# A change to a kernel

A Trainium2 kernel in Tile for eight cores. Each change is traced through the code before it is run; then its result is given, and at the end why.

## The inputs

From the reference program:

~~~python
D_MODEL = 1024
BATCH = 1
SEQ = 512
DEPTH = 2
N_MIXERS = 2
N_A_LAYERS = (DEPTH + N_MIXERS - 1) // N_MIXERS
N_B_LAYERS = DEPTH // N_MIXERS
A_HEADS = D_MODEL // 128
A_DHEAD = D_MODEL // (2 * A_HEADS)
A_VDIM = 2 * A_DHEAD
Q_BLOCK = 128
R_HEADS = max(4, D_MODEL // 256)
R_DK = D_MODEL // R_HEADS
R_DV = 2 * R_DK
CHUNK = 128
D_FF = 4 * D_MODEL
PLE_DIM = 256
EPS = 1e-6
kernel_name = "hybrid_diffattn_retnet_sqrelu_ple"
_drawn_inputs = setup_float32
def setup_float32(seed: int = 0) -> dict:
    key = jax.random.key(0)
    ks = jax.random.split(key, 24)
    f32 = jnp.float32
    def nrm(k, shape, scale):
        return jax.random.normal(k, shape, f32) * scale
    def gain(k, shape):
        return 1.0 + 0.02 * jax.random.normal(k, shape, f32)
    return {
        "x": nrm(ks[0], (BATCH, SEQ, D_MODEL), 1.0),
        "p": nrm(ks[1], (DEPTH, BATCH, SEQ, PLE_DIM), 1.0),
        "norm_mix": gain(ks[2], (DEPTH, D_MODEL)),
        "norm_mlp": gain(ks[3], (DEPTH, D_MODEL)),
        "norm_pe": gain(ks[4], (DEPTH, D_MODEL)),
        "a_w_qkv": nrm(ks[5], (N_A_LAYERS, D_MODEL, 3 * D_MODEL), D_MODEL ** -0.5),
        "a_w_o": nrm(ks[6], (N_A_LAYERS, A_HEADS * A_VDIM, D_MODEL), (A_HEADS * A_VDIM) ** -0.5),
        "a_g_q": gain(ks[7], (N_A_LAYERS, A_DHEAD)),
        "a_g_k": gain(ks[8], (N_A_LAYERS, A_DHEAD)),
        "a_lam_q1": nrm(ks[9], (N_A_LAYERS, A_DHEAD), 0.1),
        "a_lam_k1": nrm(ks[10], (N_A_LAYERS, A_DHEAD), 0.1),
        "a_lam_q2": nrm(ks[11], (N_A_LAYERS, A_DHEAD), 0.1),
        "a_lam_k2": nrm(ks[12], (N_A_LAYERS, A_DHEAD), 0.1),
        "a_g_sub": gain(ks[13], (N_A_LAYERS, A_VDIM)),
        "r_w_in": nrm(ks[14], (N_B_LAYERS, D_MODEL, 2 * R_HEADS * R_DK + 2 * R_HEADS * R_DV), D_MODEL ** -0.5),
        "r_w_out": nrm(ks[15], (N_B_LAYERS, R_HEADS * R_DV, D_MODEL), (R_HEADS * R_DV) ** -0.5),
        "r_g_gn": gain(ks[16], (N_B_LAYERS, R_DV)),
        "mlp_w1": nrm(ks[17], (DEPTH, D_MODEL, D_FF), D_MODEL ** -0.5),
        "mlp_w2": nrm(ks[18], (DEPTH, D_FF, D_MODEL), 0.5 * D_FF ** -0.5),
        "pe_w_up": nrm(ks[19], (DEPTH, PLE_DIM, D_MODEL), PLE_DIM ** -0.5),
        "pe_w_gate": nrm(ks[20], (DEPTH, D_MODEL, D_MODEL), D_MODEL ** -0.5),
    }
def setup_float32(seed=0):
    import zlib
    import numpy as np
    out = dict(_drawn_inputs(seed))
    spreads = {}
    factors = {'norm_mlp': 4.381,
     'norm_pe': 64.0,
     'a_g_q': 3.969,
     'a_g_k': 4.388,
     'a_lam_q1': 4.81,
     'a_lam_k1': 8.0,
     'a_g_sub': 3.858,
     'r_g_gn': 58.29,
     'a_lam_q2': 8.0,
     'a_lam_k2': 8.0}
    for name, (base, spread) in spreads.items():
        noise = np.random.default_rng([zlib.crc32(name.encode()), seed]).standard_normal(out[name].shape)
        drawn = base * np.exp(spread * noise) if base else spread * noise
        out[name] = __import__('jax').numpy.asarray(drawn.astype(out[name].dtype))
    for name, factor in factors.items():
        out[name] = (out[name] * factor).astype(out[name].dtype)
    return out
def setup_inputs():
    return {k: jnp.asarray(v).astype(jnp.bfloat16) for k, v in setup_float32(0).items()}
~~~

## The kernel

This version passes the check below. Parts that the changes do not touch are left out, as marked.

~~~python
import math
from contextlib import ExitStack
import concourse.bass as bass
from concourse import mybir
from concourse.masks import make_identity
AF = mybir.ActivationFunctionType
OP = mybir.AluOpType
BF = mybir.dt.bfloat16
F32 = mybir.dt.float32
F32R = mybir.dt.float32r
ALL = [list(range(8))]
EPS = 1e-6
# ... lines 13 to 18 left out
def kernel(tc, ins, outs):
# ... lines 20 to 29 left out
    ):
        def bank(dtype=F32, shape=(128, 512)):
            return pp.tile(list(shape), dtype, name="bk", tag="bk", bufs=7)
# ... lines 33 to 35 left out
        hp_ = ph.enter_context(tc.sbuf_pool(name="ph1", bufs=1))
        sp_pid = nc.sync.partition_id()
# ... lines 38 to 40 left out
        def wload(dst, src, after=None):
            d = nc.sync.dma_start(out=dst, in_=src)
            if after is not None:
                tc.add_manual_dep(d.ins, after.ins.name, SYNC, reason="weights load window")
# ... lines 45 to 48 left out
        scr = wp.tile([128, 8, 1024], BF, name="scr", tag="big", bufs=4)
        xt = [scr[:, t, :] for t in range(4)]
# ... lines 51 to 56 left out
        ident = cp.tile([128, 128], BF, name="ident")
# ... lines 58 to 78 left out
        hT = wp.tile([128, 8, 512], F32R, name="hT", tag="big", bufs=4)
        def rows(ap):
            return ap.rearrange("(k p) c -> p k c", p=128)
        def load_big(dst, src, nk, after=None):
            for k in range(0, nk, 2):
                wload(dst[:, k:k + 2, :], src[:, k:k + 2, :], after)
        def new_big(name):
            return wp.tile([128, 8, 1024], BF, name=name, tag="big", bufs=4)
        w1, w2, wg, wu = [None] * 2, [None] * 2, [None] * 2, [None] * 2
        def load_w1(i, after=None):
            w1[i] = wp.tile([128, 8, 512], BF, name=f"w1_{i}", tag="w1")
            load_big(w1[i], rows(ins["mlp_w1"][i]), 8, after)
        def load_w2(i, after=None):
            w2[i] = wp.tile([128, 4, 1024], BF, name=f"w2_{i}", tag="w2")
            load_big(w2[i], rows(ins["mlp_w2"][i]), 4, after)
        def load_wu(i, after=None):
            wu[i] = wp.tile([128, 2, 1024], BF, name=f"wu_{i}", tag="wu")
            load_big(wu[i], rows(ins["pe_w_up"][i]), 2, after)
        isrc = rows(ins["r_w_in"][0])
        osrc = rows(ins["r_w_out"][0])
        wo = new_big("wo")
        load_big(wo, rows(ins["a_w_o"][0]), 8)
        load_w1(0)
# ... lines 102 to 108 stand in the diff
        ones2 = cp.tile([128, 128], BF, name="ones2")
        nc.vector.memset(ones2[:], 0.0)
        nc.vector.memset(ones2[0:64, 0:64], 1.0)
        nc.vector.memset(ones2[64:128, 64:128], 1.0)
        zeros = cp.tile([128, 128], BF, name="zeros")
        nc.vector.memset(zeros[:], 0.0)
        onesr = cp.tile([1, 128], F32R, name="onesr")
        nc.vector.tensor_copy(onesr[:], ones[0:1, :])
        one11 = cp.tile([1, 1], F32, name="one11")
        nc.vector.memset(one11[:], 1.0)
        eps_t = cp.tile([128, 1], F32, name="eps_t")
        nc.vector.memset(eps_t[:], EPS)
        one_t = cp.tile([128, 1], F32, name="one_t")
# ... lines 122 to 142 stand in the diff
        xall = [[t[:, h] for h in range(4)] for t in xfull]
        xall.append(xall[0])
        oT = mp.tile([128, 512], BF, name="oT")
        oall = mp.tile([128, 8, 64], BF, name="oall")
        PIECES = [(0, 2), (2, 2), (4, 2), (6, 1), (7, 1)]
        part = [mp.tile([128, n, 512], BF, name=f"part{q}") for q, (_, n) in enumerate(PIECES)]
        rsb = [mp.tile([128, 8, n, 64], BF, name=f"rsb{q}") for q, (_, n) in enumerate(PIECES)]
# ... lines 150 to 156 left out
        shared = [t[:] for t in xfull] + [oall[:]] + [t[:] for t in rsb]
        shared += [rs_all[:], ssall[:], zall[0][:], zall[1][:]]
        nsem = 32
        with tc.collective(replica_groups=ALL, shared_outs=shared, sems=nsem) as cc:
# ... lines 161 to 166 left out
                s = free.pop()
                inc = cc.remote_dma_broadcast_einops(dst, src, remote_sem=s, rearrange=pat)
                cc.wait_inc(s, inc, acquire=[dst])
            def warm_pe(n):
                b = bank(F32, (128, 4, 128))
# ... lines 172 to 191 stand in the diff
            nc.vector.tensor_copy(gv0[:], gps[:])
            gmix = lambda i: gv0[:, i * 8:i * 8 + 8]
            gv = cp.tile([128, 64], F32, name="gv")
            gmlp = lambda i: gv[:, 16 + i * 8:24 + i * 8]
            gpe = lambda i: gv[:, 32 + i * 8:40 + i * 8]
            wf = [hp_.tile([128, 8, 128], F32R, name=f"wf{j}") for j in range(3)]
            def fold_qkv(j):
                nc.vector.tensor_tensor(out=wf[j][:], in0=wqkv[j],
                                        in1=gmix(0).unsqueeze(2).to_broadcast([128, 8, 128]), op=OP.mult)
            lprod = cp.tile([128, 2, 64], F32, name="lprod")
            lam4v = lam4[:].rearrange("p (a b) d -> p a b d", b=2)
            lsum = cp.tile([128, 2], F32, name="lsum")
            lexp = cp.tile([128, 2], F32, name="lexp")
            nlam = cp.tile([128, 1], F32, name="nlam")
            xln = kp.tile([128, 4], F32, name="xln")
            xrs = kp.tile([128, 4], F32, name="xrs")
            xms = kp.tile([128, 4], F32, name="xms")
            dms = hp_.tile([128, 4, 128], BF, name="dms")
            nc.scalar.activation(out=xln[:], in_=xss[:], func=AF.Ln, scale=1.0 / 1024, bias=eps_t[:, 0:1])
            nc.scalar.activation(out=xms[:], in_=xln[:], func=AF.Exp)
# ... lines 212 to 217 stand in the diff
            gsub = cp.tile([128, 1], F32, name="gsub")
            gq = cp.tile([128, 1], F32, name="gq")
            gk = gv[:, 50:51]
            def load_pT():
                pts = []
                for i in range(2):
                    pps = bank(BF, (128, 2, 64))
                    for k in range(2):
                        nc.tensor.transpose(pps[:, k, :], po[i][:, k * 128:(k + 1) * 128], ident[0:64, 0:64])
                    t = kp.tile([128, 2, 64], BF, name=f"pT{i}")
                    nc.vector.tensor_copy(t[:], pps[:])
                    pts.append(t)
                return pts
            def times_gain(res, g, name, sl=slice(0, 8)):
                t = kp.tile([128, 8, 64], F32, name=name, tag="xg", bufs=2)
                n = sl.stop - sl.start
                nc.gpsimd.tensor_tensor(out=t[:, sl, :], in0=res[:, sl, :],
                                        in1=g[:, sl].unsqueeze(2).to_broadcast([128, n, 64]), op=OP.mult)
                return t
            qps, sqs = [], []
            for j in range(2):
                ps = bank()
                for k in range(8):
                    nc.tensor.matmul(ps[:], wf[j][:, k, :], hT[:, k, :], start=k == 0, stop=k == 7)
                qps.append(ps)
                sq = sp.tile([128, 512], BF, name="sq")
                nc.scalar.activation(out=sq[:], in_=ps[:], func=AF.Square)
                sqs.append(sq)
            vps = bank(BF, (128, 64))
            nc.tensor.transpose(vps[:], vrow[:], ident[0:64, 0:64])
# ... lines 248 to 272 stand in the diff
            nc.vector.tensor_copy(lg[:], lgs[:, bass.ds(dve_pid, 1)])
            jrow = cp.tile([1, 896], F32R, name="jrow")
            for o, j in ((0, 256), (256, 384), (384, 0)):
                nc.vector.tensor_scalar(out=jrow[:, o:o + 512 - j], in0=io[:, j:512], scalar1=slope[0:1, 0:1], scalar2=None,
# ... lines 277 to 284 stand in the diff
            def v_transpose():
                vp = bank(F32, (128, 4, 128))
                for t in range(4):
                    nc.tensor.matmul(vp[:, t, :], vt[:, t * 128:(t + 1) * 128], identr[:], start=True, stop=True)
                return vp
            aT = hp_.tile([128, 4, 512], BF, name="aT")
            xres = kp.tile([128, 8, 64], F32, name="xres0", tag="xres", bufs=2)
            nc.vector.tensor_copy(xres[:], hT[:, :, bass.ds(dve_pid * 64, 64)])
            xg = times_gain(xres, gmlp(0), "xg0")
            nc.vector.scalar_tensor_tensor(out=nlam[:], in0=lexp[:, 1:2], scalar=-0.2, in1=lexp[:, 0:1],
                                           op0=OP.add, op1=OP.subtract)
            nms = hp_.tile([128, 8], F32, name="nms")
# ... lines 297 to 306 stand in the diff
                    o = 0
                    for qb in qbs:
# ... lines 309 to 314 stand in the diff
                    for c in range(2):
                        nc.tensor.matmul(pss[c][:, o:o + n], qk[0][c * 64:c * 64 + 64, qb * 128:(qb + 1) * 128],
                                         qk[1][c * 64:c * 64 + 64, 0:n], start=False, stop=True,
                                         skip_group_check=True)
                    o += n
                o = 0
                for qb in qbs:
                    n = (qb + 1) * 128
                    for c in range(2):
                        i = qb * 2 + c
                        nc.vector.reduce_max(nms[:, i:i + 1], pss[c][:, o:o + n], axis=mybir.AxisListType.X,
                                             negate=True)
                        e = hp_.tile([128, n], BF, name=f"e{i}")
                        nc.scalar.activation(out=e[:], in_=pss[c][:, o:o + n], func=AF.Exp, bias=nms[:, i:i + 1],
                                             accum_out=sums[:, i:i + 1])
                        es[i] = e
                    o += n
# ... lines 332 to 345 stand in the diff
                for kb in range(qb + 1):
# ... lines 347 to 357 stand in the diff
                                     aT[:, kb, qb * 128:(qb + 1) * 128], start=kb == 0, stop=kb == qb)
            def norm_o(po_, half):
                sq = sp.tile([128, 256], BF, name="sqh")
                nc.scalar.activation(out=sq[:], in_=po_[:], func=AF.Square)
                ss = bank(F32, (128, 256))
                nc.tensor.matmul(ss[:], ones[:], sq[:], start=True, stop=True)
                l = sp.tile([128, 256], F32, name="ol", bufs=1)
                nc.scalar.activation(out=l[:], in_=ss[:], func=AF.Ln, scale=1.0 / 128, bias=eps_t[:, 0:1])
                r = sp.tile([128, 256], F32, name="or_", bufs=1)
# ... lines 367 to 392 stand in the diff
            nc.gpsimd.affine_select(out=dtab[:], in_=dtab[:], pattern=[[1, 512]], compare_op=OP.is_ge,
                                    fill=0.0, base=0, channel_multiplier=-1)
            pT = load_pT()
            warm_pe(4)
            def project_out(nk, lhs, rhs, xres, xg, g, xb_t, ig, name, pre=None):
                banks = [bank(F32, (128, 2, 64)) for _ in range(4)]
                if pre is not None:
                    for q in range(4):
                        nc.tensor.matmul(banks[q][:].rearrange("p a b -> p (a b)"), zeros[:], ident[:],
                                         start=True, stop=False, skip_group_check=True)
                        for mm in range(2):
                            for j, k in enumerate(pre):
                                i = nc.tensor.matmul(banks[q][:, mm, :], lhs(k, q * 2 + mm), rhs(k),
                                                     start=False, stop=False, skip_group_check=True)
                nr = kp.tile([128, 8, 64], F32, name=name, tag="xres", bufs=2)
                ks = [k for k in range(nk) if pre is None or k not in pre]
                for q in range(4):
                    for mm in range(2):
                        m = q * 2 + mm
                        for j, k in enumerate(ks):
                            last = nc.tensor.matmul(banks[q][:, mm, :], lhs(k, m), rhs(k),
                                                    start=pre is None and j == 0, stop=j == len(ks) - 1,
                                                    skip_group_check=True)
                    for mm in range(2):
                        m = q * 2 + mm
                        nc.vector.scalar_tensor_tensor(out=xb_t[:, m, :], in0=banks[q][:, mm, :],
                                                       scalar=g[:, m:m + 1], in1=xg[:, m, :], op0=OP.mult, op1=OP.add)
                    gather(xall[ig][q], xb_t[:, 2 * q:2 * q + 2, :], "R p k t -> S p k R t")
                for q in range(4):
                    nc.vector.tensor_tensor(out=nr[:, 2 * q:2 * q + 2, :], in0=banks[q][:],
                                            in1=xres[:, 2 * q:2 * q + 2, :], op=OP.add)
                return nr, last
            def xk(i, k):
                return xall[i][k // 2][:, k % 2, :, :]
            def square(xr, sl, sq):
                nc.scalar.activation(out=sq[:, sl, :], in_=xr[:, sl, :], func=AF.Square)
            def own_logs(st, name):
                l = kp.tile([128, 64], F32, name=name, tag="ownl", bufs=2)
                nc.scalar.activation(out=l[:], in_=st[:], func=AF.Ln, scale=1.0 / 1024, bias=eps_t[:, 0:1])
                return l
            def stat_mm(st, sq, ks):
                for k in ks:
                    nc.tensor.matmul(st[:], ones[:], sq[:, k, :], start=k == 0, stop=k == 7)
            def up_proj(i, g):
                u = bank(F32, (128, 8, 64))
                for m in range(8):
                    for k in range(2):
# ... lines 440 to 446 stand in the diff
                nc.gpsimd.tensor_tensor(out=tg[:], in0=t[:], in1=g.unsqueeze(2).to_broadcast([128, 8, 64]), op=OP.mult)
                return t, tg
            def mlp_ple(i, ig, xres, gnext, xb_t, send, hook, warm):
                warm_pe(warm)
                sq = sp.tile([128, 8, 64], BF, name="sqo")
                square(xres, slice(0, 8), sq)
                hp = [bank() for _ in range(4)]
                for q in range(4):
                    for m in range(4):
                        for k in (2 * q, 2 * q + 1):
                            mm_ = nc.tensor.matmul(hp[m][:], w1[i][:, k, m * 128:(m + 1) * 128], xk(ig, k),
                                                   start=k == 0, stop=k == 7)
                    hook(q, mm_)
# ... lines 460 to 462 left out
                for m in range(4):
                    rl = hp_.tile([128, 512], F32 if m == 3 else BF, name=f"rl{m == 3}", bufs=1 if m == 3 else 2)
                    nc.scalar.activation(out=rl[:], in_=hp[m][:], func=AF.Relu)
                    h = hp_.tile([128, 512], BF, name=f"h{m}")
                    if m == 3:
                        nc.scalar.activation(out=h[:], in_=rl[:], func=AF.Square)
                    else:
                        nc.vector.scalar_tensor_tensor(out=h[:], in0=hp[m][:], scalar=0.0, in1=rl[:],
                                                       op0=OP.max, op1=OP.mult)
                    hh.append(h)
                l = own_logs(st, f"lm{i}")
                rs2 = kp.tile([128, 64], F32, name=f"rs2_{i}", tag="rs2")
                nc.scalar.activation(out=rs2[:], in_=l[:], func=AF.Exp, scale=-1.0)
# ... lines 476 to 481 stand in the diff
                def ffn_out(ms, fouter):
                    pss = [bank() for _ in ms]
                    for a, b in ([(f, j) for f in range(4) for j in range(len(ms))] if fouter else
                                 [(f, j) for j in range(len(ms)) for f in range(4)]):
                        nc.tensor.matmul(pss[b][:], w2[i][:, a, ms[b] * 128:(ms[b] + 1) * 128], hh[a][:],
                                         start=a == 0, stop=a == 3)
                    for j, m in enumerate(ms):
                        q = next(q for q, (m0, n) in enumerate(PIECES) if m0 <= m < m0 + n)
                        m0, n = PIECES[q]
                        if m % 2 == 0:
                            nc.scalar.copy(part[q][:, m - m0, :], pss[j][:])
                        else:
                            nc.vector.tensor_copy(part[q][:, m - m0, :], pss[j][:])
                        if m == m0 + n - 1:
                            scatter(rsb[q][:], part[q][:], "R p m (S t) -> S p R m t")
                sq2 = sp.tile([128, 8, 64], BF, name="sqo")
                state = {}
# ... lines 499 to 515 stand in the diff
                                                in1=gnext[:, sl].unsqueeze(2).to_broadcast([128, n, 64]), op=OP.mult)
                def gate_piece(q):
                    m0, n = PIECES[q]
                    if q == 0:
                        state["z"] = [bank(F32, (128, 4, 64)) for _ in range(2)]
                        state["st"] = stat_bank()
                        for h in range(2):
                            nc.tensor.matmul(state["z"][h][:].rearrange("p a b -> p (a b)"), zeros[:], hh[0][:, 0:256],
                                             start=True, stop=False, skip_group_check=True)
                    for m in range(8):
                        for k in range(m0, m0 + n):
                            nc.tensor.matmul(state["z"][m // 4][:, m % 4, :], wg[i][:, k, m * 128:(m + 1) * 128],
                                             nb[:, k, :], start=False, stop=k == 7, skip_group_check=True)
                    stat_mm(state["st"], sq2, range(m0, m0 + n))
                ffn_out([0, 1, 2], True)
                ffn_out([3], False)
                up, upg = up_proj(i, gnext)
# ... lines 533 to 551 stand in the diff
                base = nrg if gnext is not None else nr
                sgs = []
                def gate_fn(h):
                    sl = slice(2 * h, 2 * h + 2)
# ... lines 556 to 605 stand in the diff
            xres = mlp_ple(0, 0, xres, gmix(1), xb[1], send0, hook0, 3)
            warm_pe(8)
# ... lines 608 to 614 stand in the diff
                    for k in (2 * q, 2 * q + 1):
                        mm_ = nc.tensor.matmul(qps[c][:], win[:, k, c * 128:(c + 1) * 128], xk(1, k),
                                               start=k == 0, stop=k == 7)
                if q == 1:
                    st = stat_bank()
                    stat_mm(st, sq, range(8))
# ... lines 621 to 627 stand in the diff
            qkT = []
            for c in range(4):
                t = hp_.tile([128, 512], BF, name=f"rqk{c}")
                if c % 2:
                    nc.vector.tensor_copy(t[:], qps[c][:])
                else:
                    nc.scalar.copy(t[:], qps[c][:])
                qkT.append(t)
# ... lines 636 to 644 left out
            nc.vector.scalar_tensor_tensor(out=rcs[:], in0=rc0[:], scalar=1.0 / 16, in1=rc0[:], op0=OP.mult,
                                           op1=OP.mult)
            erl = hp_.tile([1, 512], F32, name="erl", tag="gc")
            nc.scalar.activation(out=erl[:], in_=rs_flat[0:1, :], func=AF.Ln)
# ... lines 649 to 651 left out
            def ret_gate(e):
# ... lines 653 to 661 left out
                sg = hp_.tile([128, 512], F32, name="gsg")
# ... lines 663 to 695 left out
            sqs = []
            for e in range(2):
# ... lines 698 to 702 left out
                nc.scalar.activation(out=sq[:], in_=ps[:], func=AF.Square)
                sqs.append(sq)
                nc.vector.scalar_tensor_tensor(out=zT[e][:], in0=ps[:], scalar=gv[:, 51 + e:52 + e], in1=g2[e][:],
                                               op0=OP.mult, op1=OP.mult)
                if e == 0:
                    scatter(zall[0][:], zT[0][:], "R p (S t) -> S p R t")
            for e in range(2):
                nc.tensor.matmul(rss[:], ones[:], sqs[e][:], start=False, stop=e == 1)
            nc.scalar.copy(ssT[:], rss[:])
            scatter(ssall[:], ssT[:], "R p (S t) -> S p R t")
            scatter(zall[1][:], zT[1][:], "R p (S t) -> S p R t")
            hs = hp_.tile([128, 4, 64], F32, name="hs")
            sv = ssall[:].rearrange("p (h b) t -> p h b t", b=2)
            nc.vector.tensor_tensor(out=hs[:], in0=sv[:, :, 0, :], in1=sv[:, :, 1, :], op=OP.add)
            hl = hp_.tile([128, 4, 64], F32, name="hl")
            nc.scalar.activation(out=hl[:], in_=hs[:], func=AF.Ln, scale=1.0 / 512)
            hf = hp_.tile([128, 4, 64], F32, name="hf")
            nc.scalar.activation(out=hf[:], in_=hl[:], func=AF.Exp, scale=-0.5)
            zn = [hp_.tile([128, 8, 64], BF, name=f"zn{e}") for e in range(2)]
            for e in range(2):
# ... lines 723 to 728 stand in the diff
            wg[1] = new_big("wg_1")
            def hook1(q, mm_):
                if q == 0:
                    load_w2(1, mm_)
                    load_wu(1, mm_)
                if q == 1:
                    load_big(wg[1], rows(ins["pe_w_gate"][1]), 8, mm_)
            yT = kp.tile([128, 8, 64], BF, name="yT")
            ydst = [xfull[1 - q // 2][0:64, (q % 2) * 2:(q % 2) * 2 + 2] for q in range(4)]
            def send1(h):
                for q in (h,):
                    yp = bank(BF, (64, 2, 128))
                    for k in range(2):
                        nc.tensor.transpose(yp[:, k, :], yT[:, q * 2 + k, :], ident[:])
                    nc.scalar.copy(yb[q], yp[:].rearrange("p a b -> p (a b)"))
# ... lines 744 to 746 left out
            mlp_ple(1, 2, xres, None, yT, send1, hook1, 3)
            ph.close()
        order.__exit__(None, None, None)
~~~

## The check

Each version is built for the chip and then run in the instruction-level simulator with its race detector on. The run must end, and the outputs must be finite and agree with the reference within bounds. A version can fail by a data race, a semaphore race, a deadlock, NaN or inf, wrong values, a read of memory that it has not written, or a refusal by the build. The simulator fills memory that was never written with NaN and refuses most reads of bytes that still belong to an earlier tile. Tile gives a tile its slot at its first write; tiles of one tag take their slots in the order in which the code first writes them, while other ready work may be reordered; a deadlock over slots is found when the kernel is built.

## Change 1, to the kernel above

~~~diff
--- before.py
+++ after.py
@@ -102,7 +102,7 @@
         load_w2(0)
         load_wu(0)
         wg[0] = new_big("wg_0")
-        load_big(wg[0], rows(ins["pe_w_gate"][0]), 4)
+        load_big(wg[0], rows(ins["pe_w_gate"][0]), 8)
         nc.scalar.preload_act_table_set("natural_log_exp_and_others")
         ones = cp.tile([128, 128], BF, name="ones")
         nc.vector.memset(ones[:], 1.0)
@@ -122,21 +122,6 @@
         nc.vector.memset(one_t[:], 1.0)
         leps = cp.tile([1, 1], F32, name="leps")
         nc.vector.memset(leps[:], math.log(256 * EPS))
-        slopes = cp.tile([128, 8], F32, name="slopes")
-        lgs = cp.tile([128, 8], F32, name="lgs")
-        for h in range(8):
-            nc.gpsimd.memset(slopes[:, h:h + 1], 2.0 ** (-(h + 1)))
-            nc.gpsimd.memset(lgs[:, h:h + 1], math.log(1.0 - 2.0 ** (-5 - h // 2)))
-        io = hp_.tile([1, 512], F32, name="io")
-        nc.gpsimd.iota(io[:], pattern=[[1, 512]], base=-511, channel_multiplier=0,
-                       allow_small_or_imprecise_dtypes=True)
-        cmask = cp.tile([128, 128], BF, name="cmask")
-        nc.gpsimd.memset(cmask[:], 0.0)
-        nc.gpsimd.affine_select(out=cmask[:], in_=cmask[:], pattern=[[-1, 128]], compare_op=OP.is_ge,
-                                fill=-1.0e30, base=0, channel_multiplier=1)
-        io2 = hp_.tile([128, 512], F32, name="io2")
-        nc.gpsimd.iota(io2[:], pattern=[[1, 512]], base=0, channel_multiplier=-1,
-                       allow_small_or_imprecise_dtypes=True)
         dtab = cp.tile([128, 512], F32, name="dtab")
         xb = [mp.tile([128, 8, 64], BF, name=f"xb{i}") for i in range(3)]
         xfull = [mp.tile([128, 4, 2, 8, 64], BF, name=f"xfull{i}") for i in range(2)]
@@ -172,20 +157,38 @@
                 for w in range(n):
                     nc.tensor.matmul(b[:], zeros[:], zeros[:].unsqueeze(1).to_broadcast([128, 4, 128]),
                                      start=w == 0, stop=w == n - 1)
-            warm_pe(6)
+            warm_pe(4)
             xss = kp.tile([128, 4], F32, name="xss")
             def square_x(t):
-                nc.scalar.activation(out=scr[:, 7, :], in_=xt[t], func=AF.Square, accum_out=xss[:, t:t + 1])
+                if t < 2:
+                    nc.gpsimd.scalar_tensor_tensor(out=part[0][:].rearrange("p a b -> p (a b)"), in0=xt[t], scalar=1.0,
+                                                   in1=xt[t], op0=OP.mult, op1=OP.mult, accum_out=xss[:, t:t + 1])
+                else:
+                    nc.scalar.activation(out=scr[:, 7, :], in_=xt[t], func=AF.Square, accum_out=xss[:, t:t + 1])
+            slopes = cp.tile([128, 8], F32, name="slopes")
+            lgs = cp.tile([128, 8], F32, name="lgs")
+            for h in range(8):
+                nc.gpsimd.memset(slopes[:, h:h + 1], 2.0 ** (-(h + 1)))
+                nc.gpsimd.memset(lgs[:, h:h + 1], math.log(1.0 - 2.0 ** (-5 - h // 2)))
+            io = hp_.tile([1, 512], F32, name="io")
+            nc.gpsimd.iota(io[:], pattern=[[1, 512]], base=-511, channel_multiplier=0,
+                           allow_small_or_imprecise_dtypes=True)
+            cmask = cp.tile([128, 128], BF, name="cmask")
+            nc.gpsimd.memset(cmask[:], 0.0)
+            nc.gpsimd.affine_select(out=cmask[:], in_=cmask[:], pattern=[[-1, 128]], compare_op=OP.is_ge,
+                                    fill=-1.0e30, base=0, channel_multiplier=1)
+            io2 = hp_.tile([128, 512], F32, name="io2")
+            nc.gpsimd.iota(io2[:], pattern=[[1, 512]], base=0, channel_multiplier=-1,
+                           allow_small_or_imprecise_dtypes=True)
             for t in range(4):
                 tp = bank(BF, (128, 8, 128))
                 for k in range(8):
                     nc.tensor.transpose(tp[:, k, :], xt[t][:, k * 128:(k + 1) * 128], ident[:])
                 nc.vector.tensor_copy(hT[:, 0:4, t * 128:(t + 1) * 128], tp[:, 0:4, :])
                 nc.scalar.copy(hT[:, 4:8, t * 128:(t + 1) * 128], tp[:, 4:8, :])
-                if t in (1, 2):
-                    square_x(t - 1)
-            square_x(2)
-            square_x(3)
+            for t in range(4):
+                square_x(t)
+            warm_pe(5)
             gps = bank(BF, (128, 16))
             nc.tensor.transpose(gps[:], vrow0[:], ident[0:16, 0:16])
             gv0 = cp.tile([128, 16], F32, name="gv0")
@@ -212,6 +215,15 @@
             nc.scalar.activation(out=xrs[:], in_=xln[:], func=AF.Exp, scale=-0.5)
             fold_qkv(0)
             fold_qkv(1)
+            fold_qkv(2)
+            win = new_big("win")
+            def load_win(j, after=None):
+                c0 = ((sp_pid >> 1) * 256, (sp_pid >> 1) * 256 + 1024, sp_pid * 256 + 4096, sp_pid * 256 + 2048)[j]
+                o = (0, 256, 768, 512)[j]
+                for k in (0, 4):
+                    wload(win[:, k:k + 4, o:o + 256], isrc[:, k:k + 4, bass.ds(c0, 256)], after)
+            load_win(0)
+            load_win(1)
             for t in range(4):
                 nc.vector.tensor_scalar(out=dms[:, t, :], in0=ident[:], scalar1=xms[:, t:t + 1], scalar2=64 * EPS,
                                         op0=OP.mult, op1=OP.mult)
@@ -248,25 +260,6 @@
             nc.vector.tensor_copy(gv[:], vps[:])
             nc.vector.tensor_scalar(out=gsub[:], in0=gv[:, 48:49], scalar1=0.8, scalar2=None, op0=OP.mult)
             nc.vector.tensor_scalar(out=gq[:], in0=gv[:, 49:50], scalar1=0.125, scalar2=None, op0=OP.mult)
-            fold_qkv(2)
-            vtp = bank()
-            qk = []
-            def vT_proj(ks):
-                for k in ks:
-                    nc.tensor.matmul(vtp[:], wf[2][:, k, :], hT[:, k, :], start=k == 0, stop=k == 7)
-            for j in range(2):
-                ss = bank()
-                nc.tensor.matmul(ss[:], ones[:], dms[:].rearrange("p a b -> p (a b)"), start=True, stop=False)
-                nc.tensor.matmul(ss[:], ones2[:], sqs[j][:], start=False, stop=True)
-                l = hp_.tile([128, 512], F32, name=f"qkl{j}", tag="qkl")
-                nc.scalar.activation(out=l[:], in_=ss[:], func=AF.Ln, scale=1.0 / 64)
-                r = hp_.tile([128, 512], F32, name=f"qkr{j}", tag="qkr")
-                nc.scalar.activation(out=r[:], in_=l[:], func=AF.Exp, scale=-0.5)
-                t = hp_.tile([128, 512], F32R, name=f"qk{j}")
-                nc.vector.scalar_tensor_tensor(out=t[:], in0=qps[j][:], scalar=gq[:, 0:1] if j == 0 else gk,
-                                               in1=r[:], op0=OP.mult, op1=OP.mult)
-                qk.append(t)
-            vT_proj(range(8))
             slope = cp.tile([128, 1], F32, name="slope")
             nc.vector.tensor_copy(slope[:], slopes[:, bass.ds(dve_pid, 1)])
             lg = cp.tile([128, 1], F32, name="lg")
@@ -277,8 +270,27 @@
                                         op0=OP.mult)
             nc.gpsimd.tensor_tensor(out=lprod[:], in0=lam4v[:, :, 0, :], in1=lam4v[:, :, 1, :], op=OP.mult)
             nc.vector.reduce_sum(lsum[:], lprod[:], axis=mybir.AxisListType.X)
+            vtp = bank()
+            qk = []
+            def vT_proj(ks):
+                for k in ks:
+                    nc.tensor.matmul(vtp[:], wf[2][:, k, :], hT[:, k, :], start=k == 0, stop=k == 7)
+            for j in range(2):
+                ss = bank()
+                nc.tensor.matmul(ss[:], ones[:], dms[:].rearrange("p a b -> p (a b)"), start=True, stop=False)
+                nc.tensor.matmul(ss[:], ones2[:], sqs[j][:], start=False, stop=True)
+                vT_proj(range(4 * j, 4 * j + 4))
+                l = hp_.tile([128, 512], F32, name=f"qkl{j}", tag="qkl")
+                nc.scalar.activation(out=l[:], in_=ss[:], func=AF.Ln, scale=1.0 / 64)
+                r = hp_.tile([128, 512], F32, name=f"qkr{j}", tag="qkr")
+                nc.scalar.activation(out=r[:], in_=l[:], func=AF.Exp, scale=-0.5)
+                t = hp_.tile([128, 512], F32R, name=f"qk{j}")
+                nc.vector.scalar_tensor_tensor(out=t[:], in0=qps[j][:], scalar=gq[:, 0:1] if j == 0 else gk,
+                                               in1=r[:], op0=OP.mult, op1=OP.mult)
+                qk.append(t)
             nc.scalar.activation(out=lexp[:], in_=lsum[:], func=AF.Exp)
             vt = hp_.tile([128, 512], F32R, name="vt")
+            nc.scalar.copy(vt[:], vtp[:])
             identr = hp_.tile([128, 128], F32R, name="identr")
             nc.gpsimd.tensor_copy(identr[:], ident[:])
             v = hp_.tile([128, 4, 128], BF, name="v")
@@ -297,10 +309,11 @@
             sums = hp_.tile([128, 8], F32, name="sums")
             rc = hp_.tile([128, 8], F32, name="rc")
             es, dg = {}, {}
-            def scores(qbs):
+            pre = {}
+            def score_bias(qbs):
                 w = sum((qb + 1) * 128 for qb in qbs)
                 o0 = 0 if len(qbs) == 2 else 384 + 512 - w
-                pss = [bank() for _ in range(2)]
+                pss = pre[qbs[0]] = [bank() for _ in range(2)]
                 for c in range(2):
                     nc.tensor.matmul(pss[c][:, 0:w], onesr[:], jrow[:, o0:o0 + w], start=True, stop=False,
                                      skip_group_check=True)
@@ -309,6 +322,8 @@
                         o += (qb + 1) * 128
                         nc.tensor.matmul(pss[c][:, o - 128:o], ident[:], cmask[:], start=False, stop=False,
                                          skip_group_check=True)
+            def scores(qbs):
+                pss = pre[qbs[0]]
                 o = 0
                 for qb in qbs:
                     n = (qb + 1) * 128
@@ -332,14 +347,15 @@
             def diags(qb, n):
                 i = qb * 2
                 nc.vector.reciprocal(out=rc[:, i:i + n], in_=sums[:, i:i + n])
+                nc.vector.tensor_scalar(out=rc[:, i + 1:i + n:2], in0=rc[:, i + 1:i + n:2], scalar1=nlam[:, 0:1],
+                                        scalar2=None, op0=OP.mult)
                 for c in range(n):
                     d = hp_.tile([128, 128], BF, name=f"dg{i + c}", tag="dg", bufs=8)
-                    if c % 2 == 0:
+                    if n == 4:
+                        nc.scalar.activation(out=d[:], in_=ident[:], func=AF.Copy, scale=rc[:, i + c:i + c + 1])
+                    else:
                         nc.vector.tensor_scalar(out=d[:], in0=ident[:], scalar1=rc[:, i + c:i + c + 1], scalar2=None,
                                                 op0=OP.mult)
-                    else:
-                        nc.vector.tensor_scalar(out=d[:], in0=ident[:], scalar1=rc[:, i + c:i + c + 1],
-                                                scalar2=nlam[:, 0:1], op0=OP.mult, op1=OP.mult)
                     dg[i + c] = d
             def combine(qb):
                 tp = bank(F32, (128, 4, 128))
@@ -347,11 +363,8 @@
                     for c in range(2):
                         nc.tensor.matmul(tp[:, kb, :], es[qb * 2 + c][:, kb * 128:(kb + 1) * 128], dg[qb * 2 + c][:],
                                          start=c == 0, stop=c == 1)
-                h = (qb + 2) // 2
-                qs = slice(qb * 128, (qb + 1) * 128)
-                nc.vector.tensor_copy(aT[:, 0:h, qs], tp[:, 0:h, :])
-                if qb >= 1:
-                    nc.scalar.copy(aT[:, h:qb + 1, qs], tp[:, h:qb + 1, :])
+                cp_ = nc.vector.tensor_copy if qb >= 2 else nc.scalar.copy
+                cp_(aT[:, 0:qb + 1, qb * 128:(qb + 1) * 128], tp[:, 0:qb + 1, :])
             def weighted(qb, po_):
                 for kb in range(qb + 1):
                     nc.tensor.matmul(po_[:, (qb % 2) * 128:(qb % 2) * 128 + 128], v[:, kb, :],
@@ -367,26 +380,29 @@
                 nc.scalar.activation(out=r[:], in_=l[:], func=AF.Exp, scale=-0.5)
                 nc.vector.scalar_tensor_tensor(out=oT[:, half * 256:(half + 1) * 256], in0=po_[:], scalar=gsub[:, 0:1],
                                                in1=r[:], op0=OP.mult, op1=OP.mult)
+            score_bias([3])
+            score_bias([2])
             scores([3])
             scores([2])
-            nc.vector.tensor_copy(vt[:], vtp[:])
+            score_bias([1, 0])
             diags(3, 2)
             scores([1, 0])
+            vp = v_transpose()
             diags(2, 2)
-            vp = v_transpose()
             combine(3)
+            combine(2)
             diags(0, 4)
             nc.vector.tensor_tensor(out=v[:], in0=vp[:], in1=xrs[:].unsqueeze(2).to_broadcast([128, 4, 128]),
                                     op=OP.mult)
-            combine(2)
             poh = [bank(F32, (128, 256)) for _ in range(2)]
             combine(1)
             combine(0)
             weighted(3, poh[1])
             weighted(2, poh[1])
-            norm_o(poh[1], 1)
             weighted(1, poh[0])
             weighted(0, poh[0])
+            norm_o(poh[1], 1)
+            warm_pe(1)
             norm_o(poh[0], 0)
             scatter(oall[:], oT[:], "R p (S t) -> S p R t")
             nc.scalar.activation(out=dtab[:], in_=io2[:], func=AF.Exp, scale=lg[:, 0:1])
@@ -440,7 +456,7 @@
                         nc.tensor.matmul(u[:, m, :], wu[i][:, k, m * 128:(m + 1) * 128], pT[i][:, k, :],
                                          start=k == 0, stop=k == 1)
                 t = kp.tile([128, 8, 64], F32, name=f"up{i}", tag="up", bufs=2)
-                nc.scalar.copy(t[:], u[:])
+                nc.scalar.activation(out=t[:], in_=u[:], func=AF.Copy, scale=0.5)
                 if g is None:
                     return t, t
                 tg = kp.tile([128, 8, 64], F32, name=f"upg{i}", tag="up", bufs=2)
@@ -476,6 +492,7 @@
                 nr = kp.tile([128, 8, 64], F32, name=f"xmlp{i}", tag="xres", bufs=2)
                 nb = kp.tile([128, 8, 64], BF, name=f"xmlpb{i}", tag="xmlpb")
                 gp = gpe(i)
+                xpg = times_gain(xres, gp, f"xpg{i}", slice(6, 8))
                 nrg = None
                 if gnext is not None:
                     nrg = kp.tile([128, 8, 64], F32, name=f"xmlpg{i}", tag="xg", bufs=2)
@@ -499,17 +516,19 @@
                 def reduce_piece(q):
                     m0, n = PIECES[q]
                     sl = slice(m0, m0 + n)
-                    if q == 0:
-                        state["sps"] = bank(F32, (128, 8, 64))
-                    sps = state["sps"]
+                    sps = bank(F32, (128, n, 64))
                     for r in range(8):
-                        nc.tensor.matmul(sps[:, sl, :], ident[:], rsb[q][:, r, :, :], start=r == 0, stop=r == 7)
+                        nc.tensor.matmul(sps[:], ident[:], rsb[q][:, r, :, :], start=r == 0, stop=r == 7)
                     tmp = hp_.tile([128, 2, 64], F32, name="mtmp", bufs=2)
                     rb = rs2[:].unsqueeze(1).to_broadcast([128, n, 64])
-                    nc.vector.tensor_tensor(out=tmp[:, 0:n, :], in0=sps[:, sl, :], in1=rb, op=OP.mult)
+                    nc.vector.tensor_tensor(out=tmp[:, 0:n, :], in0=sps[:], in1=rb, op=OP.mult)
+                    if n == 1:
+                        nc.vector.scalar_tensor_tensor(out=nb[:, m0, :], in0=tmp[:, 0, :], scalar=gp[:, m0:m0 + 1],
+                                                       in1=xpg[:, m0, :], op0=OP.mult, op1=OP.add)
                     nc.vector.tensor_tensor(out=nr[:, sl, :], in0=tmp[:, 0:n, :], in1=xres[:, sl, :], op=OP.add)
-                    nc.vector.tensor_tensor(out=nb[:, sl, :], in0=nr[:, sl, :],
-                                            in1=gp[:, sl].unsqueeze(2).to_broadcast([128, n, 64]), op=OP.mult)
+                    if n > 1:
+                        nc.vector.tensor_tensor(out=nb[:, sl, :], in0=nr[:, sl, :],
+                                                in1=gp[:, sl].unsqueeze(2).to_broadcast([128, n, 64]), op=OP.mult)
                     square(nr, sl, sq2)
                     if gnext is not None:
                         nc.gpsimd.tensor_tensor(out=nrg[:, sl, :], in0=nr[:, sl, :],
@@ -533,19 +552,20 @@
                 ffn_out([4, 5], False)
                 reduce_piece(0)
                 ffn_out([6], False)
+                gate_piece(0)
                 reduce_piece(1)
-                gate_piece(0)
                 ffn_out([7], False)
                 gate_piece(1)
                 reduce_piece(2)
                 reduce_piece(3)
                 gate_piece(2)
+                gate_piece(3)
                 reduce_piece(4)
-                gate_piece(3)
                 gate_piece(4)
                 l = own_logs(state["st"], f"lp{i}")
                 r = kp.tile([128, 64], F32, name=f"rp{i}", tag="rp")
                 nc.scalar.activation(out=r[:], in_=l[:], func=AF.Exp, scale=-0.5)
+                nc.scalar.preload_act_table_set("exp_and_others")
                 nr2 = None
                 if gnext is not None:
                     nr2 = kp.tile([128, 8, 64], F32, name=f"xple{i}", tag="xres", bufs=2)
@@ -556,50 +576,39 @@
                     zt = hp_.tile([128, 2, 64], F32, name=f"zt{h}")
                     nc.vector.tensor_tensor(out=zt[:], in0=state["z"][h // 2][:, (h % 2) * 2:(h % 2) * 2 + 2, :],
                                             in1=r[:].unsqueeze(1).to_broadcast([128, 2, 64]), op=OP.mult)
-                    nc.vector.tensor_scalar(out=zt[:], in0=zt[:], scalar1=-44.0, scalar2=None, op0=OP.max)
-                    nc.scalar.activation(out=zt[:], in_=zt[:], func=AF.Exp, scale=-1.0)
-                    nc.scalar.activation(out=zt[:], in_=zt[:], func=AF.Ln, bias=one_t[:, 0:1])
                     sg = hp_.tile([128, 2, 64], F32, name=f"sg{h}")
-                    nc.scalar.activation(out=sg[:], in_=zt[:], func=AF.Exp, scale=-1.0)
+                    nc.scalar.activation(out=sg[:], in_=zt[:], func=AF.Tanh, scale=0.5)
                     sgs.append(sg)
                 def apply_fn(h):
                     sl = slice(2 * h, 2 * h + 2)
                     gu = hp_.tile([128, 2, 64], F32, name=f"gu{h}")
-                    nc.vector.tensor_tensor(out=gu[:], in0=sgs[h][:], in1=upg[:, sl, :], op=OP.mult)
+                    nc.vector.scalar_tensor_tensor(out=gu[:], in0=sgs[h][:], scalar=1.0, in1=upg[:, sl, :], op0=OP.add,
+                                                   op1=OP.mult)
                     nc.vector.tensor_tensor(out=xb_t[:, sl, :], in0=gu[:], in1=base[:, sl, :], op=OP.add)
                     send(h)
-                gate_fn(0)
-                gate_fn(1)
-                gate_fn(2)
-                apply_fn(0)
-                gate_fn(3)
-                apply_fn(1)
-                apply_fn(2)
-                apply_fn(3)
+                for h in range(4):
+                    gate_fn(h)
+                for h in range(4):
+                    apply_fn(h)
                 if gnext is not None:
+                    nc.scalar.preload_act_table_set("natural_log_exp_and_others")
                     for h in range(4):
                         sl = slice(2 * h, 2 * h + 2)
-                        nc.vector.tensor_tensor(out=nr2[:, sl, :], in0=sgs[h][:], in1=up[:, sl, :], op=OP.mult)
+                        nc.vector.scalar_tensor_tensor(out=nr2[:, sl, :], in0=sgs[h][:], scalar=1.0, in1=up[:, sl, :],
+                                                       op0=OP.add, op1=OP.mult)
                         nc.vector.tensor_tensor(out=nr2[:, sl, :], in0=nr2[:, sl, :], in1=nr[:, sl, :], op=OP.add)
                 return nr2
             xres, mark = project_out(8, lambda k, m: wo[:, k, m * 128:(m + 1) * 128], lambda k: oall[:, k, :],
                                      xres, xg, gmlp(0), xb[0], 0, "xres1")
             ph.close()
             hp_ = ph.enter_context(tc.sbuf_pool(name="ph2", bufs=1, reuse_waits="tile"))
-            win = new_big("win")
+            wout = [new_big("wout0"), None]
             def hook0(q, mm_):
                 if q == 0:
-                    for k in (4, 6):
-                        wload(wg[0][:, k:k + 2, :], rows(ins["pe_w_gate"][0])[:, k:k + 2, :], mm_)
+                    load_win(2, mm_)
+                    load_win(3, mm_)
                 if q == 1:
-                    c0 = (sp_pid >> 1) * 256
-                    for k in (0, 4):
-                        wload(win[:, k:k + 4, 0:256], isrc[:, k:k + 4, bass.ds(c0, 256)], mm_)
-                        wload(win[:, k:k + 4, 256:512], isrc[:, k:k + 4, bass.ds(c0 + 1024, 256)], mm_)
-                if q == 2:
-                    for k in (0, 4):
-                        wload(win[:, k:k + 4, 768:1024], isrc[:, k:k + 4, bass.ds(sp_pid * 256 + 4096, 256)], mm_)
-                        wload(win[:, k:k + 4, 512:768], isrc[:, k:k + 4, bass.ds(sp_pid * 256 + 2048, 256)], mm_)
+                    load_big(wout[0], osrc[:, 0:8, :], 8, mm_)
             def send0(h):
                 for q in (h,):
                     gather(xall[1][q], xb[1][:, 2 * q:2 * q + 2, :], "R p k t -> S p k R t")
@@ -608,7 +617,6 @@
             sq = sp.tile([128, 8, 64], BF, name="sqo")
             square(xres, slice(0, 8), sq)
             xg = times_gain(xres, gmlp(1), "xg1")
-            wout = [new_big("wout0"), None]
             qps = [bank() for _ in range(4)]
             for q in range(4):
                 for c in range(4):
@@ -621,7 +629,6 @@
                     l1 = own_logs(st, "l1")
                     nc.scalar.activation(out=rs_own[:], in_=l1[:], func=AF.Exp, scale=-0.5)
                     gather(rs_all[:], rs_own[:], "R p t -> S p R t")
-            load_big(wout[0], osrc[:, 0:8, :], 8, mm_)
             wout[1] = new_big("wout1")
             load_big(wout[1], osrc[:, 8:16, :], 8, mm_)
             load_w1(1, mm_)
@@ -723,6 +730,7 @@
                 nc.vector.tensor_tensor(out=zn[e][:].rearrange("p (h b) t -> p h b t", b=2),
                                         in0=zall[e][:].rearrange("p (h b) t -> p h b t", b=2),
                                         in1=hf[:].unsqueeze(2).to_broadcast([128, 4, 2, 64]), op=OP.mult)
+            warm_pe(9)
             xres, mark = project_out(16, lambda k, m: wout[k // 8][:, k % 8, m * 128:(m + 1) * 128],
                                      lambda k: zn[k % 2][:, k // 2, :], xres, xg, gmlp(1), xb[2], 2, "xres4",
                                      pre=range(0, 16, 2))
~~~

### Trace

1. Hunks in order.
   - `wg[0]` loads 8 row blocks up front (tag `big`).
   - `slopes`, `lgs`, `io`, `cmask`, `io2` move inside the collective.
   - `square_x` for t<2 goes to GpSimd, with `part[0]` as scratch and `xss` as accumulator; the warm_pe counts change.
   - `fold_qkv(2)` moves up, and `win` is created and half loaded there.
   - The q/k normalisation moves down, V projection is split in halves, and `vt` is copied by ScalarE.
   - `scores` splits into `score_bias` and `scores`; `diags` scales `rc` in place; `combine` uses one copy; the order of calls changes.
   - `up_proj` scales by 0.5, `xpg` joins tag `xg`, `reduce_piece` takes its own bank, and gate pieces move.
   - The sigmoid becomes a Tanh with table preloads.
   - `hook0` loads the rest of `win` and `wout0`; `warm_pe(9)` is added.

2. Tag `big`, bufs=4. First writes run scr, wo, wg_0, hT, win, wout0, wout1, wg_1. Does `win` wait on something later than itself? It needs the slot of `scr`. The printed readers of `scr` are the transposes and `square_x`, all earlier in the code. The source of `wqkv` is left out. If it is in `scr`, its last use is `fold_qkv(2)`, now directly above `win = new_big("win")`. No printed later reader of `scr` remains. `wout0` then takes the slot of hT, last read by `nc.vector.tensor_copy(xres[:], hT...)` before `project_out`. `wout1` takes the slot of wo, and wg_1 that of wg_0, last read in mlp_ple(0). All releases precede their takers.

3. Coverage of `win`: j=0 gives source (pid>>1)*256 to columns 0:256; j=1 gives +1024 to 256:512; j=2 gives pid*256+4096 to 768:1024; j=3 gives pid*256+2048 to 512:768. k in (0,4) covers 8 blocks. These are the four removed pairs, so every column is written before the qps matmuls. For `wg[0]`, nk=8 gives k=0,2,4,6, which replaces the removed (4,6) load.

4. Names in `hook0`: `wout = [new_big("wout0"), None]` stands above it, and the later rebinding is removed, so index 1 is filled afterwards in the same list. `mm_` for the wout1 load comes from the qps loop. Bound correctly.

5. GpSimd squares. `out=part[0]` flattens [128,2,512] to [128,1024] bf16, and `xt[t]` is [128,1024] bf16. `part` is created before the collective. Both trips, t=0 and t=1, write the whole scratch, and ScalarE later overwrites it in `ffn_out`; the tile tracking orders those WAW pairs. `xss` columns 0,1 come from GpSimd and 2,3 from ScalarE, all before the Ln. All operands are in SBUF, as GpSimd needs, and the accumulator is fp32. Is an accumulator output legal on this engine, and does it sum when op1 is mult? The Trainium skill does not say. No printed line refuses it; it stays the main open risk.

6. Moved constants. `slopes` and `lgs` are filled before the dynamic reads by `dve_pid`; `io` before the `jrow` copies; `cmask` before `score_bias`; `io2` before the dtab Exp. Each writer precedes its reader.

7. Banks, tag `bk`, 7 slots. By the time of `score_bias([3])`, qps, vtp and both ss have their readers earlier (`vt` is now copied above). The run is: biases [3] and [2] hold 4; their scores read them with reduce_max and Exp; bias [1,0] makes at most 6; `vp` makes 7. The `tp` of combine(3) is the 8th and needs a bank of qb 3, whose Exp reads stand earlier. combine(2) takes the second. Then poh takes the pair of qb 2. The `vp` reader comes before poh. No release waits on a later taker.

8. Score widths. [3]: w=512, o0=384, ending at 896. [2]: w=384, o0=512. [1,0]: w=256+128=384, o0=0. `jrow` has 896 entries. The start matmul covers 0:w before the mask matmul and the qk matmul of that bank, and `pre[qbs[0]]` keys 3, 2, 1 match. Inside `project_out`, `pre` is a parameter and only shadows. Accumulation is intact.

9. `vT_proj(range(0,4))` starts at k=0 and range(4,8) stops at k=7. The intervening ss group is in another bank, so its start flag clears nothing of vtp.

10. `diags(3,2)`: i=6, slice 7:8:2 is column 7. `diags(0,4)`: slice 1:4:2 is columns 1 and 3, the c=1 components of qb 0 and 1. Each is multiplied once by `nlam`, written before the scores. The Copy activation takes a [128,1] fp32 SBUF scale. That gives the former product. `combine` copies all of 0:qb+1, so no block of aT is missed.

11. `xg`, bufs=2: xg0 A, xpg0 B, xmlpg0 A, xg1 B, xpg1 A. xg0 is last read in `project_out`; xpg0 in reduce_piece(4), before xg1; xmlpg0 in apply_fn of the first mlp, before xpg1. Is unwritten data read? `xpg` is written at 6:8 and read only for n==1, m0=6 and 7. The value tmp*gp + xres*gp equals nr*gp.

12. Does a gate piece outrun its input? The order is reduce 0, gate 0, reduce 1, gate 1, reduce 2, reduce 3, gate 2, gate 3, reduce 4, gate 4. Each gate follows its reduce. Stat matmuls run k=0 to 7 in order. Banks after the two z banks: reduce 1, ffn 7, reduce 2, 3, 4, five in all, so all 7 fit even in strict rotation. The next bank, in send1, comes after all four gate_fn calls, which read z. Also, each `sps` now has its own start flag over its own bank.

13. Gate arithmetic: sigmoid(z) = 0.5*(1+tanh(z/2)). `up` carries 0.5 and `upg` inherits it, so (tanh+1)*upg and (tanh+1)*up equal the old products in both the gnext and None branches. Tanh saturates, so the removed -44 clamp protects nothing now. `exp_and_others` holds tanh, and Copy is in every set; loads are placed before any activation that needs another set, such as the later Ln.

14. `warm_pe(1)` has start and stop both true; `warm_pe(9)` precedes the four project_out banks and its tile has no reader. `zeros` is written. SBUF totals cannot be formed and growth is small.

15. Forecast: slot order, bank counts and values all close. The riskiest memory access is the early DMA into `win` over `scr`, closed by `fold_qkv(2)` standing above it. The remaining doubt is the GpSimd accumulator form of step 5, which would be a build refusal or wrong values if it failed. A pass is expected.

Verdict before the run: it passes the check (chance of passing: 73 in 100).

### Result

The version was refused by the build.

~~~text
ValueError: I-304: Engine Pool is invalid for TensorScalarPtr instruction. Must be DVE. A scalar_tensor_tensor runs only on the Vector engine (DVE), and the compiler refuses the program. Use nc.vector.scalar_tensor_tensor
~~~

## Trying a fix

The message refuses a TensorScalarPtr instruction on Engine Pool: a scalar_tensor_tensor runs only on DVE. The only printed call of that kind on GpSimd is the one the change put into `square_x`, `nc.gpsimd.scalar_tensor_tensor(...)`, reached for t = 0 and 1. Step 5 doubted only its accumulator; the instruction itself is barred from that engine. A repair has to supply the sum of squares of `xt[t]` in `xss[:, t:t + 1]` without that instruction on GpSimd. Moving the whole call to the Vector engine would end the refusal but take the squaring off GpSimd. A `nc.gpsimd.tensor_tensor` product, a form the kernel already uses there, keeps it, and `nc.vector.reduce_sum`, as for `lsum`, gives the sum. The other printed scalar_tensor_tensor calls are on `nc.vector`.

~~~diff
--- before.py
+++ after.py
@@ -162,6 +162,7 @@
             def square_x(t):
                 if t < 2:
-                    nc.gpsimd.scalar_tensor_tensor(out=part[0][:].rearrange("p a b -> p (a b)"), in0=xt[t], scalar=1.0,
-                                                   in1=xt[t], op0=OP.mult, op1=OP.mult, accum_out=xss[:, t:t + 1])
+                    sqx = part[0][:].rearrange("p a b -> p (a b)")
+                    nc.gpsimd.tensor_tensor(out=sqx, in0=xt[t], in1=xt[t], op=OP.mult)
+                    nc.vector.reduce_sum(xss[:, t:t + 1], sqx, axis=mybir.AxisListType.X)
                 else:
                     nc.scalar.activation(out=scr[:, 7, :], in_=xt[t], func=AF.Square, accum_out=xss[:, t:t + 1])
~~~

Both replacement forms already stand elsewhere in the kernel, so this refusal should go. The product is rounded to bf16 before the sum over 1024 elements, which moves the mean square very little, and the reduction writes fp32. The second product waits for the first reduction over `part[0]`, and no cycle arises. The remaining risk is a fault hidden by the early refusal, in the left-out lines or in the Tanh gate, the bank order or the early load of `win`. Chance of passing: 79 in 100.

The patched version passed the check.

The run confirms that the patch cures the fault for the check; the patched version was not run on a chip. The squaring of `xt[0]` and `xt[1]` stays on GpSimd. It gives up the fused sum: each of the two trips now costs an added `nc.vector.reduce_sum`, and the sum is taken over products rounded to bf16. No other printed line needs the same mend.

## Why change 1 failed

The case turns on the pairing of engine and instruction: the build accepts a `scalar_tensor_tensor` on the Vector engine and refuses it on GpSimd. Shapes, memories and order play no part in it, and the message does not blame the accumulator output. The rule comes from the message. Before the change, `square_x` used only `nc.scalar.activation`, so these lines never met it.

On a chip. The build refuses this version, so no program exists and nothing reaches a chip.

The trace in hindsight. Step 5 went wrong. It asked whether an accumulator output is legal on GpSimd and whether it sums when op1 is mult, and went on because "No printed line refuses it". The question was too narrow: the instruction itself was never tested against the engine. The step also said "All operands are in SBUF, as GpSimd needs", which covers memory alone. Step 15 kept the doubt, tied it to the accumulator form and named a build refusal as one outcome, yet wrongly forecast a pass.

The printed code gave a hint: each printed `scalar_tensor_tensor` in the kernel before the change is on `nc.vector`, while the printed compute work on `nc.gpsimd` uses `tensor_tensor`, `tensor_copy`, `memset`, `iota` and `affine_select`. The changed line was the only printed one to pair GpSimd with it. That is a warning, not proof; the rule itself had to be known.

Step 5 is also inexact about the later writes of `part[0]`: in `ffn_out`, ScalarE writes its first half (m = 0) and the Vector engine its second (m = 1). The order it claims does not depend on that.

Step 7 is wrong where it says that poh takes the pair of qb 2. A tile gets its slot at its first write, and `poh` is first written in `weighted`, after `combine(1)` and `combine(0)`. In strict rotation those two take the pair of qb 2, and `poh` takes the pair of `scores([1, 0])`, whose readers also stand earlier. The step's conclusion is unharmed.

Step 2 leaves the source of `wqkv` open, since its lines are not printed. Its "All releases precede their takers" and the "closed" of step 15 are therefore shown only for the printed readers of `scr`. The patched version passed with that slot order in place, but the pass does not show where `wqkv` lies.

To carry over. When a change moves an operation to another engine, check that this exact instruction is allowed on that engine before its operands and order; `scalar_tensor_tensor` on GpSimd is refused by the build, and an instruction and engine pairing used nowhere else in the printed lines of a passing kernel deserves a strong doubt in the forecast.
